# A change to a kernel

A Trainium2 kernel in raw Bass. Each change is traced through the code before it is run; then its result is given, and at the end why.

## The inputs

From the reference program:

~~~python
D_MODEL = 1024
BATCH = 1
SEQ = 1024
DEPTH = 1
DEC_BATCH = 8
DEC_SEQ = 4
PAST_LEN = 8192
PAGE_SIZE = 128
MIX_WIDTH = D_MODEL
POOL_WIDTH = MIX_WIDTH // 2
CONV_WIDTH = MIX_WIDTH - POOL_WIDTH
POOL_WINDOWS = (2, 4, 8, 16)
N_POOL_GROUPS = len(POOL_WINDOWS)
POOL_GROUP = POOL_WIDTH // N_POOL_GROUPS
POOL_STATE = max(POOL_WINDOWS) - 1
CONV_KERNEL = 31
CONV_STATE = CONV_KERNEL - 1
N_IN = POOL_WIDTH + 2 * CONV_WIDTH
PEER_HEADS = 8
PEER_KEY_DIM = 256
PEER_HALF = PEER_KEY_DIM // 2
N_KEYS = 128
N_EXPERTS = N_KEYS * N_KEYS
PEER_TOPK = 16
PEER_BLOCK = 128
N_MOD = 6
EPS = 1e-6
kernel_name = 'hybrid_pool_conformer_peer_adaln_step'
_drawn_inputs = setup_inputs
def setup_inputs(seed: int = 0) -> dict:
    key = jax.random.key(seed)
    ks = jax.random.split(key, 24)
    f32 = jnp.float32
    nrm = lambda k, shp, s: (jax.random.normal(k, shp, f32) * s).astype(f32)
    D = D_MODEL
    return {
        'x_prompt': nrm(ks[0], (BATCH, SEQ, D), 1.0),
        'x_sample': nrm(ks[1], (DEC_BATCH, DEC_SEQ, D), 1.0),
        'state_pool': nrm(ks[2], (DEPTH, DEC_BATCH, POOL_STATE, POOL_WIDTH), 1.0),
        'state_conv': nrm(ks[3], (DEPTH, DEC_BATCH, CONV_STATE, CONV_WIDTH), 0.5),
        'c_prompt': nrm(ks[4], (BATCH, D), 1.0),
        'c_sample': nrm(ks[5], (DEC_BATCH, D), 1.0),
        'w_ada': nrm(ks[6], (DEPTH, D, N_MOD * D), 0.5 * D ** -0.5),
        'b_ada': nrm(ks[7], (DEPTH, N_MOD * D), 0.02),
        'g_norm1': 1.0 + nrm(ks[8], (DEPTH, D), 0.05),
        'g_norm2': 1.0 + nrm(ks[9], (DEPTH, D), 0.05),
        'w_in': nrm(ks[10], (DEPTH, D, N_IN), D ** -0.5),
        'b_in': nrm(ks[11], (DEPTH, N_IN), 0.02),
        'w_pool': nrm(ks[12], (DEPTH, N_POOL_GROUPS, POOL_GROUP, POOL_GROUP), POOL_GROUP ** -0.5),
        'pool_scale': 1.0 + nrm(ks[13], (DEPTH, POOL_WIDTH), 0.1),
        'conv_w': nrm(ks[14], (DEPTH, CONV_KERNEL, 1, CONV_WIDTH), CONV_KERNEL ** -0.5),
        'conv_b': nrm(ks[15], (DEPTH, CONV_WIDTH), 0.02),
        'ln_g': 1.0 + nrm(ks[16], (DEPTH, CONV_WIDTH), 0.05),
        'ln_b': nrm(ks[17], (DEPTH, CONV_WIDTH), 0.02),
        'w_out': nrm(ks[18], (DEPTH, MIX_WIDTH, D), MIX_WIDTH ** -0.5),
        'b_out': nrm(ks[19], (DEPTH, D), 0.02),
        'w_query': nrm(ks[20], (DEPTH, D, PEER_HEADS * PEER_KEY_DIM), D ** -0.5),
        'sub_keys': nrm(ks[21], (DEPTH, PEER_HEADS, 2, N_KEYS, PEER_HALF), PEER_HALF ** -0.5),
        'u_table': nrm(ks[22], (DEPTH, N_EXPERTS, D), D ** -0.5),
        'v_table': nrm(ks[23], (DEPTH, N_EXPERTS, D), PEER_HEADS ** -0.5),
        'g_final': 1.0 + nrm(jax.random.fold_in(key, 99), (D,), 0.05),
    }
def setup_inputs(seed=0):
    import zlib
    import numpy as np
    out = dict(_drawn_inputs(seed))
    spreads = {}
    factors = {'g_norm2': 4.178,
     'b_in': 2.816,
     'pool_scale': 2.735,
     'conv_b': 8.0,
     'ln_g': 6.482,
     'ln_b': 21.447,
     'b_out': 6.887}
    for name, (base, spread) in spreads.items():
        noise = np.random.default_rng([zlib.crc32(name.encode()), seed]).standard_normal(out[name].shape)
        drawn = base * np.exp(spread * noise) if base else spread * noise
        out[name] = __import__('jax').numpy.asarray(drawn.astype(out[name].dtype))
    for name, factor in factors.items():
        out[name] = (out[name] * factor).astype(out[name].dtype)
    return out
~~~

## The kernel

This version passes the check below. Parts that the changes do not touch are left out, as marked.

~~~python
from contextlib import ExitStack
import concourse.bass as bass
from concourse import mybir
F32 = mybir.dt.float32
U32 = mybir.dt.uint32
ALU = mybir.AluOpType
ACT = mybir.ActivationFunctionType
AX = mybir.AxisListType.X
P = 128
D = 1024
KC = D // P
T = 1024
NB = T // P
NS = 8
TS = 4
S = NS * TS
NT = T + S
NR = 1 + NS
G = 4
WIN = [2, 4, 8, 16]
PS = 15
CK = 31
CS = CK - 1
GW = G * P
EPS = 1e-6
H = 8
K = 16
NKEY = 128
HALF = 512
CH = 4
NCH = P // CH
LAG = NCH // 2
V_LAG = LAG + 1
NSG = S // 4
PARTS = 4
PK = H * K // PARTS
PIECES = 6
HK2 = H * K // 2
NU = 6
NV = 5
RING = 3
LAST = NB - 1
SB = NB
GROUPS = [[0, 1], [2, 3, 4], [5, 6, 7, SB]]
# ... lines 45 to 51 stand in the diff
NSLOT = (NPP + 1) * NCH
DENSE = [[2, 3]]
DENSE_OF = {b: (r, q) for r, bs in enumerate(DENSE) for q, b in enumerate(bs)}
NDB = 2
DT = NDB * P
NTILE = NKEY + NDB
W_LAG = 4
VD_LAG = 6
NROUND = NKEY + VD_LAG
UNIT = 4
NUNIT = DT // UNIT
STOK = 16
NSTAGE = DT // STOK
IC = 8
NCHUNK = NKEY // IC
NUD, NVD, NGE = 4, 6, 4
MAXP = 3 * P
MAXN = MAXP + S
W_IN, W_OUT, W_Q = (2, 1, 0), (0, 1), (0, 1, 2, 3)
HK = KC // 2
def group_tiles(g):
    out = [("in", g, m, h) for m in range(3) for h in range(2)]
    out += [("out", g, n, i, h) for n in range(len(PASSES[g])) for i in range(2) for h in range(2)]
    return out + [("q", g, q, h) for q in range(PARTS) for h in range(2)]
HEAD = [t for t in group_tiles(0) if t[0] == "in"]
TAIL = [t for t in group_tiles(0) if t[0] != "in"]
TILES = [("ada", n, h) for n in range(4) for h in range(2)] + HEAD + [("ada", n, h) for n in range(4, 10) for h in range(2)]
TILES += TAIL + [("ada", n, h) for n in (10, 11) for h in range(2)]
FIRST = len(TILES)
PLACE = [0, 1, 2, 3, 4, 5, 6, 7] + [8, 10, 0, 1, 2, 3] + [6, 9, 8, 10, 0, 1, 2, 3, 6, 9, 8, 10]
PLACE += [0, 1, 2, 3] + [10, 8, 0, 1, 2, 3, 10, 0] + [1, 2, 3, 10]
for g_ in range(1, NG):
    TILES += group_tiles(g_)
TILE_NO = {t: i for i, t in enumerate(TILES)}
PLACE += [i % 2 for i in range(len(TILES) - FIRST)]
NTH = [sum(1 for j in range(i) if PLACE[j] == PLACE[i]) for i in range(len(TILES))]
BEFORE = [max([j for j in range(i) if PLACE[j] == PLACE[i]], default=None) for i in range(len(TILES))]
OUT_NO = {t: i for i, t in enumerate(t for t in TILES if t[0] == "out")}
Q_NO = {t: i for i, t in enumerate(t for t in TILES if t[0] == "q")}
def rows(b):
    return P if b < NB else S
SCORES = [(0, 0), (1, 0), (2, 0), (0, 1), (1, 1), (2, 1), (3, 0), (3, 1)]
SCORES += [(part, b) for bs in GROUPS[1:] for part in range(PARTS) for b in bs]
SCORE_NO = {x: i for i, x in enumerate(SCORES)}
TOPS = [(part, b) for b in range(NB + 1) for part in range(PARTS)]
TOP_NO = {x: i for i, x in enumerate(TOPS)}
def query_steps(g):
    out = []
    for part in range(PARTS):
        bs = GROUPS[g]
        out += [("q", part, b, 0) for b in bs] + [("q", part, bs[0], 1)]
        for a, b in zip(bs, bs[1:]):
            out += [("q", part, b, 1), ("s", part, a)]
        out.append(("s", part, bs[-1]))
    return out
def first_piece(b):
    return 0 if b < 2 else 2
def top_steps(todo):
    out = []
    for i, x in enumerate(todo):
        was = todo[i - 1:i]
        out += [("top", *x, j) for j in range(first_piece(x[1]), 1)] + [("exp", *w) for w in was]
        out += [("top", *x, j) for j in range(max(1, first_piece(x[1])), 3)] + [("nrm", *w) for w in was]
        half = [(w[1], w[0] // 2) for w in was if w[0] % 2 and w != (1, SB) and w[1] in POS_OF]
        out += [("turn", *h) for h in half] + [("turned", *h) for h in half] + [("top", *x, i) for i in (3, 4, 5)]
    b = todo[-1][1]
    if b in DENSE_OF:
        return out + [("gap", 1), ("exp", *todo[-1]), ("gap", 1), ("nrm", *todo[-1])]
    return out + [("gap", 1), ("exp", *todo[-1]), ("turn", b, 1), ("turned", b, 1), ("gap", 1), ("nrm", *todo[-1])]
def mixer_steps(g):
    bs = GROUPS[g]
    out = [("state",), ("gap", 1)] if SB in bs else []
    for i, b in enumerate(bs):
        out += ([("gap", 1)] if i >= 2 else []) + [("xn", b)] + ([("gap", 1)] if i == 1 else []) + [("x", a) for a in bs[i - 1:i]]
    out += [("gap", 1), ("x", bs[-1])]
    out += [("gap", 1)] if SB in bs else []
    out += [("in", g, m, h, c) for m in range(3) for h in range(2) for c in range(G)] + [("box", g)]
    out += [("conv", g, c, i) for c in range(G) for i in range(4)]
    out += [("pool", g, c) for c in range(G)]
    out += [("mean", g), ("gap", 1), ("centre", g), ("square", g), ("gap", 1), ("var", g), ("silu", g), ("gap", 1)]
    for n, bl in enumerate(PASSES[g]):
        out += [("out", b, n, i, h) for i in range(2) for h in range(2) for b in bl]
        out += [("gap", 1)] + [("add", b) for b in bl if b != SB]
        out += [("gap", 2), ("add", SB)] if SB in bl else []
        out += [("gap", 1)] + [("norm", b) for b in bl if b != SB]
        out += [("gap", 1)] + [("turn2", b) for b in bl if b != SB]
        if SB in bl:
            out += [("gap", 2), ("norm", SB), ("gap", 1), ("turn2", SB)]
    return out
COST = {"state": 3, "x": 1.5, "mean": 2.7, "var": 2.7, "out": 3.6, "turn2": 2, "q": 3.8, "s": 1.2, "state_out": 2}
COST_BLOCK = {"in": 0.88, "conv": 1.77, "pool": 0.45}
def lay_out():
    slots = [[] for _ in range(NSLOT)]
    load = [0] * len(slots)
    scored = {}
    def cost(i):
        if i[0] in COST_BLOCK:
            return COST_BLOCK[i[0]] * sum(rows(b) for b in GROUPS[i[1]]) / P
        return COST.get(i[0], 0) / (2 if i[0] == "q" and i[2] == SB else 1)
    def fill(items, at, room):
        last = at
        for i in items:
            if i[0] == "gap":
                at = max(at, last + i[1])
                continue
            if i[0] == "s":
                at = max(at, scored.get("last", 0) + 1)
            while load[at] >= (9 if at < LAG else room):
                if LAG <= at < NCH:
                    load[at + 1] += load[at] - room
                at += 1
            slots[at].append(i)
            load[at] += cost(i)
            last = at
            if i[0] == "s":
                scored["last"], scored[i[1:]] = at, at
                for h in range(2):
                    slots[at].append(("best", *i[1:], h))
        return at
    def spread(items, s0, s1):
        n = sum(1 for i in items if i[0] == "top")
        at, last = float(s0), s0
        for i in items:
            if i[0] == "gap":
                at = max(at, last + i[1])
                continue
            if i[0] == "top" and i[3] == first_piece(i[2]) and i[1:3] in scored:
                at = max(at, scored[i[1:3]] + 1)
            last = int(at)
            if i[0] == "turn" and (last - V_LAG) % LAG > LAG - 6:
                last = at = last + LAG - (last - V_LAG) % LAG
            slots[last].append(i)
            if i[0] == "top":
                step, left = max(s1 - at, 1) / n, PIECES - 1 - i[3]
                if i[1] == 0 and left and i[2] in POS_OF:
                    step = min(step, max(NCH * POS_OF[i[2]] - 4 - at, 0) / left) if i[2] else step
                at += step
                n -= 1
        return last
    at = 5
    for g in range(1, NG):
        steps = mixer_steps(g) + [("gap", 1)] + query_steps(g)
        if SB in GROUPS[g]:
            steps += [("state_out", s) for s in range(4)]
        at = fill(steps, at, ROOM[g])
    spread(top_steps([(part, 0) for part in range(1, PARTS)]), 0, 18)
    slots[5] += [("exp", 0, 0), ("nrm", 0, 0)]
    last = 0
# ... lines 200 to 207 stand in the diff
    at = max(s for s, todo in enumerate(steps) if any(x[0] not in pieces for x in todo)) + 2
    ends = []
    for r, bs in enumerate(DENSE):
        at = max(at, max(s for s, todo in enumerate(steps) if ("nrm", PARTS - 1, bs[-1]) in todo) + 2)
        slots[at] += [("numbers", r, q) for q in range(NDB)]
        for u in range(NUNIT):
            slots[at + u // GEN_UNITS[r]].append(("unit", r, u))
# ... lines 215 to 222 stand in the diff
    slots = [[] for _ in range(NSLOT)]
    taken = {NCH * (p + 1) + V_LAG: ("row", p) for p in range(NPP)}
    for r, at in enumerate(ends):
        for q in range(NDB):
            while any(abs(at - s) < 3 for s in taken):
                at += 1
            taken[at] = ("dense", r, q)
    for s in sorted(taken):
        slots[s].append(taken[s])
    order = [taken[s] for s in sorted(taken)] + [("row", NPP)]
    return slots, order
def build(nc, x_prompt, x_sample, state_pool, state_conv, c_prompt, c_sample, w_ada, b_ada, g_norm1, g_norm2,
          w_in, b_in, w_pool, pool_scale, conv_w, conv_b, ln_g, ln_b, w_out, b_out, w_query, sub_keys,
          u_table, v_table, g_final, y_prompt, y_sample, pool_prompt, conv_prompt, pool_sample, conv_sample):
    x1_dram = nc.dram_tensor("x1_scratch", [NT, D], F32, kind="Internal").ap()
    h2_dram = nc.dram_tensor("h2_scratch", [NB + 1, P, D], F32, kind="Internal").ap()
    mod_dram = nc.dram_tensor("mod_scratch", [12, P, P], F32, kind="Internal").ap()
    g_dram = [nc.dram_tensor(f"gates_scratch{r}", [NDB, NCHUNK, P, P // STOK, IC, STOK], F32, kind="Internal").ap() for r in range(len(DENSE))]
    with ExitStack() as ctx:
        def sb(name, shape, dt=F32):
            return ctx.enter_context(nc.sbuf_tensor(name, shape, dt))
        def sem(name):
            return ctx.enter_context(nc.semaphore(name))
        ps = [ctx.enter_context(nc.psum_tensor(f"bank{i}", [P, HALF], F32)) for i in range(8)]
        acc = ps[0:2]
        PAIR = ((2, 3), (4, 5))
        PROJ = (4, 5, 2, 3)
        ident = sb("ident", [P, P])
        mean_w = sb("mean_w", [P, P])
        ones1 = sb("ones1", [1, P])
        eps_c = sb("eps_c", [P, 1])
        sel = sb("sel", [P, S])
        iota = sb("iota", [P, K])
        inv = sb("inv", [P, G, 16])
        par = sb("par", [P, 36])
        bi, cb, lg, lb, psc, g1t = (par[:, a:z] for a, z in ((0, 12), (12, 16), (16, 20), (20, 24), (24, 28), (28, 36)))
        cw = sb("cw", [P, CK, G])
        modt = sb("modt", [P, 2, KC, NR])
        keyt = sb("keyt", [P, 2 * H, NKEY])
        wpn = sb("wpn", [P, G, P])
        wpw = sb("wpw", [P, G, P])
        gt1 = sb("gt1", [P, D])
        mod2 = sb("mod2", [P, 4, D])
        S2, A2, GT2 = range(3)
        gfin = mod2[:, 3]
        wring = sb("wring", [P, 2, HK, HALF])
        hbuf = sb("hbuf", [P, KC * MAXN])
        h1t = hbuf[:, :].rearrange("p (k n) -> p k n", k=KC)
        sq, rs = h1t[:, 0:G], h1t[:, G]
        bout = hbuf[0:1, KC * MAXN - D:KC * MAXN]
        mixt = sb("mixt", [P, 2 * G, MAXN])
        h2t = [hbuf[:, i * D:(i + 1) * D].rearrange("p (k t) -> p k t", k=KC) for i in range(3)]
        h2t.append(hbuf[:, 3 * D:3 * D + KC * S].rearrange("p (k t) -> p k t", k=KC))
        st_out = hbuf[0:S, 0:4 * GW].rearrange("p (s n) -> p s n", s=4)
        new_rows = hbuf[:, 4 * GW:4 * GW + 2 * G * S].rearrange("p (a g t) -> p a g t", a=2, g=G)
        BX = PS - 1
        box_a = mixt[:, 0:G, 0:BX + MAXP]
        box_b = hbuf[:, 0:3 * (BX + MAXP)].rearrange("p (g n) -> p g n", g=3)
        BS0, BS1 = 3 * (BX + MAXP), 3 * (BX + MAXP) + G * NS * (BX + TS)
        box_as = hbuf[:, BS0:BS1].rearrange("p (g b n) -> p g b n", g=G, b=NS)
        box_bs = hbuf[:, BS1:BS1 + 3 * NS * (BX + TS)].rearrange("p (g b n) -> p g b n", g=3, b=NS)
        zc = sb("zc", [P, G, CS + MAXP])
        zp = sb("zp", [P, G, PS + MAXP])
        zcs = sb("zcs", [P, G, NS, CS + TS])
        zps = sb("zps", [P, G, NS, PS + TS])
        dring = sb("dring", [P, 8, P])
        xr = sb("xr", [P, 2, D])
        sst = sb("sst", [P, 2, 4])
        nst = sb("nst", [P, 2, 4])
        u_ring = sb("u_ring", [P, NU, D])
        v_ring = sb("v_ring", [P, NV + 1, D])
        h2 = sb("h2", [P, 2, D])
        y = sb("y", [P, D])
        scratch = sb("scratch", [P, D])
        st = sb("st", [P, 6])
        qt = sb("qt", [P, 2, 4, P])
        s_mem = sb("s_mem", [P, 4, 4, NKEY])
        tops = sb("tops", [P, PARTS, 2, 4 * K])
        work = sb("work", [P, 2 * K * K])
        comb, comb_rep, s_rep = work[:, 0:K * K], work[:, K * K:2 * K * K], work[:, K * K:K * K + NKEY]
# ... lines 303 to 420 left out
        END_BLOCK = [POS[x[1]] if x[0] == "row" else DENSE[x[1]][x[2]] for x in END_ORDER]
        SPREAD_AT = (0, 1)
        def dots_before(s):
            return sum(1 for todo in dense[:s] for x in todo if x[0] == "round" and 0 <= x[2] - NDB - 1 < NKEY)
        def turns_before(s):
            return sum(1 for todo in steps[:s] for x in todo if x[0] == "turn")
        turned = [sum(1 for s_ in range(V_LAG + LAG * i) for step in steps[s_] if step[0] == "turn") for i in range(2 * NPP)]
        turned.append(2 * NPP + 1)
        def halves(s):
            return min(max((s - V_LAG) // LAG + 1, 0), 2 * NPP) + (s >= NPP * NCH + NSG + 2)
        def v_chunk(s):
            return divmod(s - V_LAG, NCH) if 0 <= s - V_LAG < NPP * NCH else None
# ... lines 433 to 442 left out
        TOP_MEM = {2: 4, 3: 0, 4: 1, 5: 2, 6: 3, 7: 4, SB: 0}
        def best(part, b):
# ... lines 445 to 447 left out
            m = tops[:, part] if q == 4 else s_mem[:, q].rearrange("p a m -> p (a m)").rearrange("p (r v k) -> p r v k", r=PARTS, v=2)[:, part]
# ... lines 449 to 454 left out
        def h2_cols(b):
            return h2t[3] if b == SB else h2t[GROUPS[GROUP_OF[b]].index(b)]
# ... lines 457 to 460 left out
        def prompt_cols(g):
            return P * sum(1 for b in GROUPS[g] if b < NB)
# ... lines 463 to 477 left out
        for bs in GROUPS:
            XUSE += ([("state", 0), ("state", 1)] if SB in bs else []) + [("x", b) for b in bs] + [("x1", b) for b in bs]
        XNO = {use: i for i, use in enumerate(XUSE)}
        transfers = [[] for _ in range(NSLOT)]
        for s_, todo in enumerate(steps):
            for step in todo:
# ... lines 484 to 486 left out
                elif kind == "x":
                    transfers[s_].append(("xr", XNO["x", step[1]] + 2))
                elif kind == "in" and step[2:] == (2, 1, G - 1):
                    transfers[s_].append(("bout", step[1]))
                elif kind == "add":
                    transfers[s_ + 1].append(("x1", step[1]))
                    if step[1] == LAST:
                        transfers[s_ + 1].append(("gt1",))
                elif kind == "norm":
                    transfers[s_ + 2].append(("h2", step[1]))
                    if step[1] == LAST:
                        transfers[s_ + 2].append(("mod2",))
                elif kind == "turn2" and step[1] < LAST:
                    transfers[s_ + 1].append(("xr", XNO["x1", step[1]] + 2))
                elif kind == "state_out":
                    transfers[s_ + 1].append(("state", step[1]))
        transfers[12].append(("mod",))
# ... lines 504 to 534 left out
        def _(sp):
# ... lines 536 to 539 left out
            def xr_load(i):
# ... lines 541 to 559 left out
                else:
                    src = x_prompt[0, b * P:(b + 1) * P, :] if b < NB else x_sample.rearrange("b t d -> (b t) d")
# ... lines 562 to 575 left out
            def h2_load(p):
                b = POS[p]
# ... lines 578 to 597 left out
            def ud_load(r, t):
# ... lines 599 to 601 left out
                else:
                    sp.wait_ge(h2_ps, NB + 1)
                    sp.wait_ge(x1_ready, NB + 1)
                    sp.wait_ge(s_ps, len(SCORES))
                    for i in range(2):
                        sp.wait_ge(x1_stored[i], 16 * (NB // 2 + 1 - i))
                        sp.wait_ge(h2_stored[i], 16 * (NB // 2 - i))
                if t < NDB:
                    b = DENSE[r][t]
# ... lines 611 to 615 left out
            def vd_load(r, i):
# ... lines 617 to 622 left out
                if n == 0:
                    sp.wait_ge(s_used, PARTS * (NB - 1))
# ... lines 625 to 637 left out
            def dense_transfers(*step):
# ... lines 639 to 648 left out
                elif kind == "round":
# ... lines 650 to 659 left out
            def sample_gt1():
                sp.wait_ge(x1_ready, NB)
                for r in range(NS):
                    mod_row(sp, gt1[r * TS:(r + 1) * TS, :], 2, 1 + r, TS, gt1s_in)
            def sample_mod2():
                sp.wait_ge(h2_ready, NB)
# ... lines 666 to 725 left out
            for s, todo in enumerate(transfers):
                for t in todo:
# ... lines 728 to 743 left out
                p = s // NCH
                for step in dense[s]:
                    dense_transfers(*step)
                if s % NCH == NCH - 2 and 0 < p < NPP:
                    h2_load(p + 1)
                for end in ends[s - 1] if s else []:
                    f = END_NO[end]
                    y_store(f)
                    if f < NB - 1:
                        y_load(f + 1)
            sp.wait_ge(x1_stored[SB % 2], 16 * (SB // 2 + 1))
# ... lines 755 to 758 left out
            sp.wait_ge(y_ready, NB + 1)
            for j in range(TS):
                sp.dma_start(y_sample[:, j, :], y[j * S:j * S + NS, :]).then_inc(y_stored, 16)
            sp.wait_ge(y_stored, NB * 16 + TS * 16)
            sp.wait_ge(st_stored, 16 * (4 + 2 * NS))
        @block.gpsimd
        def _(pool):
# ... lines 766 to 816 left out
            def u_fetch(b, k):
                n = b * P + k
                if k % PK == 0:
                    if b < NPP:
                        pool.wait_ge(found, TOP_NO[k // PK, POS[b]] + 1)
# ... lines 822 to 849 left out
            for p in range(NPP + 1):
                for c in range(NCH):
# ... lines 852 to 854 left out
                    if v_chunk(p * NCH + c):
                        b, vc = v_chunk(p * NCH + c)
                        for j in range(CH):
                            v_fetch(b, vc * CH + j)
# ... lines 859 to 865 left out
        def _(act):
            act.wait_ge(c_in, 32)
            act.activation(csil, csil, ACT.Silu).then_inc(csil_ready, 1)
            def diagonals(g, c, q):
                if g == NG - 1 and c == 0 and q == 0:
                    act.wait_ge(s_used, PARTS * len(GROUPS[1]))
# ... lines 872 to 881 left out
            def x_columns(b):
                act.wait_ge(xt_ps, b + 1)
                t0, n = cols(b)
                for k in range(KC):
                    if b < NB:
                        last = act.activation(h1t[:, k, t0:t0 + n], ps[pair(b)[k // 4]][:, k % 4 * P:(k % 4 + 1) * P], ACT.Identity,
                                              bias=modt[:, 0, k, 0:1], scale=modt[:, 1, k, 0:1])
                if b == SB:
# ... lines 890 to 936 left out
            def h2_columns(b):
                act.wait_ge(h2_ps, b + 1)
                for h in range(2 if b < NB else 0):
                    last = act.activation(h2_cols(b)[:, 4 * h:4 * h + 4, :], ps[pair(b)[h]][:, :].rearrange("p (a t) -> p a t", a=4), ACT.Copy)
                if b == SB:
# ... lines 942 to 949 left out
            def take_scores(part, b):
                act.wait_ge(s_ps, SCORE_NO[part, b] + 1)
                if SCORE_NO[part, b] >= 2 * PARTS + 2:
                    act.wait_ge(s_used, SCORE_NO[part, b] - 2 * PARTS - 1)
# ... lines 954 to 990 left out
            def gates_taken(r, q):
# ... lines 992 to 995 left out
                else:
                    act.wait_ge(mix_ps, NB + 1)
# ... lines 998 to 1015 left out
            def unit_out(r, u):
# ... lines 1017 to 1019 left out
                if n == 0:
                    act.wait_ge(h2_ready, NB + 1)
# ... lines 1022 to 1046 left out
            def dense_step(*step):
                if step[0] == "numbers":
                    gates_taken(*step[1:])
                elif step[0] == "unit":
                    second_keys(*step[1:])
                elif step[0] == "last":
                    unit_out(step[1], NUNIT - 1)
                else:
                    dense_round(*step[1:])
# ... lines 1056 to 1102 left out
            for part, b in SCORES[:2 * PARTS]:
# ... lines 1104 to 1108 left out
            for p in range(NPP + 1):
                for c in range(NCH):
                    if v_chunk(p * NCH + c):
                        b, vc = v_chunk(p * NCH + c)
                        h, i = divmod(vc, LAG)
# ... lines 1114 to 1120 left out
                    for end in ends[p * NCH + c]:
                        fin_root(END_NO[end])
                    for step in dense[p * NCH + c]:
                        dense_step(*step)
# ... lines 1125 to 1128 left out
                    for step in steps[p * NCH + c]:
# ... lines 1130 to 1174 left out
            fin_root(NB)
        @block.vector
        def _(dve):
# ... lines 1178 to 1206 left out
            def sample_columns():
                t0, n = cols(SB)
                dve.wait_ge(xt_taken, SB + 1)
# ... lines 1210 to 1222 left out
            def glu(g, c):
# ... lines 1224 to 1228 left out
                if SB in GROUPS[g]:
# ... lines 1230 to 1234 left out
            def boxes(g):
                dve.wait_ge(hp_ready, g * G + G)
                todo = [(box_a, box_b, zp, BX + prompt_cols(g))]
                if SB in GROUPS[g]:
                    todo.append((box_as, box_bs, zps, BX + TS))
                for a, b, z, n in todo:
# ... lines 1241 to 1276 left out
            def add_x(b):
# ... lines 1278 to 1280 left out
                if b < NB:
# ... lines 1282 to 1292 left out
            def norm(b):
                n = rows(b)
                x, h = xr_at("x1", b)[0:n], norm_tile(b)
                if b < NB:
# ... lines 1297 to 1343 left out
            def piece(part, b, i):
# ... lines 1345 to 1352 left out
                elif i == 2:
                    if b < 2:
                        key_top(part, b, 3)
                    if (part, b) == (PARTS - 1, 0):
# ... lines 1357 to 1382 left out
            def normalise(part, b):
# ... lines 1384 to 1390 left out
                if b in DENSE_OF and part == PARTS - 1:
# ... lines 1392 to 1394 left out
            def transposed_numbers(b, h):
                p = POS_OF[b]
                if b < NB:
# ... lines 1398 to 1411 left out
            def dots(b, c, j0, j1):
                if c == 0 and j0 == 0:
                    if b >= 2:
                        dve.wait_ge(h2_in, 16 * (b - 1 if b < NPP else NPP - 2 + P // S))
                for j in range(j0, j1):
# ... lines 1417 to 1444 left out
            def dense_step(*step):
                if step == ("numbers", 0, 0):
                    for a in range(P // K):
                        dve.tensor_scalar(iota_e[:, a * K:(a + 1) * K], iota[:, :], float(a * K), None, ALU.add)
                    dve.memset(one_c, 1.0)
                    dve.drain().then_inc(const_e_ready, 1)
                elif step[0] == "unit":
                    first_keys(*step[1:])
                elif step[0] == "round":
                    dense_weights(*step[1:])
            def weigh(b, h):
                if b < NPP:
                    dve.wait_ge(gel_ready, PARTS * b + 2 * h + 2)
# ... lines 1458 to 1462 left out
                else:
                    dve.wait_ge(gel_ready, PARTS * NPP + 1)
# ... lines 1465 to 1475 left out
            def finish(end):
                f = END_NO[end]
                dve.wait_ge(gfin_in, 16)
                dve.wait_ge(gt2_in, 16 if f < NB else 16 * (1 + TS))
# ... lines 1480 to 1492 left out
                dve.wait_ge(y_in, 16 * (f + 1 if f < NB else NB + TS))
# ... lines 1494 to 1534 left out
            for p in range(NPP + 1):
                for c in range(NCH):
                    todo = dense[p * NCH + c]
                    for end in ends[p * NCH + c]:
                        finish(end)
                    for j in range(CH):
                        if p < NPP or c < NSG:
                            dots(p, c, j, j + 1)
                        for step in todo[j * len(todo) // CH:(j + 1) * len(todo) // CH]:
                            dense_step(*step)
                    dve.drain()
                    for step in steps[p * NCH + c]:
# ... lines 1547 to 1554 left out
                        elif kind == "x" and step[1] == SB:
# ... lines 1556 to 1586 left out
                    if p == NPP - 1 and c == NCH - 1:
# ... lines 1588 to 1592 left out
        def _(pe):
# ... lines 1594 to 1618 left out
            def x_turned(b):
                pe.wait_ge(xn_ready, b + 1)
                n = rows(b)
                if SB in GROUPS[GROUP_OF[b]]:
# ... lines 1623 to 1625 left out
                for k in range(KC):
                    out = ps[pair(b)[k // 4]][:, k % 4 * P:(k % 4 + 1) * P] if b < NB else ps[pair(b)[0]][:, k * S:(k + 1) * S]
                    last = pe.transpose(out, xr_at("x", b)[0:n, k * P:(k + 1) * P], ident[0:n, 0:n])
                last.then_inc(xt_ps, 1)
            def project(g, m, h, c):
# ... lines 1631 to 1634 left out
                elif m == 0 and c == 0:
                    pe.wait_ge(xt_taken, GROUPS[g][-1] + 1)
                    if SB in GROUPS[g]:
# ... lines 1638 to 1646 left out
            def convolve(g, c, q0, q1):
                np = prompt_cols(g)
                if q0 == 0:
# ... lines 1650 to 1652 left out
                    if SB in GROUPS[g]:
# ... lines 1654 to 1656 left out
                for q in range(q0, q1):
                    pe.wait_ge(diag_ready, batch_no(g, c, q) + 1)
                    for j in range(4 * q, min(4 * q + 4, CK)):
                        last = pe.matmul(ps[2 + c % 2][:, 0:np], diag_at(g, c, j), zc[:, c, j:j + np], start=(j == 0), stop=(j == CK - 1))
                        if SB in GROUPS[g]:
# ... lines 1662 to 1664 left out
            def pool_out(g, c):
# ... lines 1666 to 1669 left out
                if SB in GROUPS[g]:
# ... lines 1671 to 1677 left out
                if SB in GROUPS[g]:
# ... lines 1679 to 1717 left out
            def h2_turned(b):
                pe.wait_ge(h2_ready, b + 1)
                for k in range(KC):
                    if b < NB:
# ... lines 1722 to 1740 left out
            def scores(part, b):
# ... lines 1742 to 1747 left out
                for a in range(4):
                    if b < NB:
# ... lines 1750 to 1755 left out
            def numbers(b, h, s):
                p = POS_OF[b]
                pe.wait_ge(found, TOP_NO[2 * h + 1, b] + 1)
                if b + h:
                    pe.wait_ge(eidt_ready, 2 * p + h if b < NB else 2 * p)
# ... lines 1761 to 1764 left out
                if b < NB:
# ... lines 1766 to 1792 left out
                i = 2 * b + h
                pe.wait_ge(act_ready, i + 1)
                if dots_before(s):
                    pe.wait_ge(ge_ready, dots_before(s))
                pe.wait_ge(eidt_ready, turned[i])
                if i:
                    pe.wait_ge(act_taken, i)
                if b < NPP:
                    for a in range(2):
                        last = pe.matmul(ps[6][a * HK2:(a + 1) * HK2, P:2 * P], act_w[:, h * HK2:(h + 1) * HK2], ident[:, :], start=True, stop=True)
                    last.then_inc(act_ps, 1)
                else:
                    pe.matmul(ps[6][:, P:P + S], act_w[:, :], sel[:, :], start=True, stop=True).then_inc(act_ps, 1)
            def gates_turned(r, q):
                n = NDB * r + q
                pe.wait_ge(numbers_ready, n + 1)
                if n == 0:
                    pe.wait_ge(s_taken, len(SCORES))
                    pe.wait_ge(qt_ready, len(SCORES))
                    pe.wait_ge(st_ready, 4)
                elif q == 0:
                    pe.wait_ge(ut_ready, 2 * NTILE * r)
                    pe.wait_ge(dacc_free, NDB * r)
                else:
                    pe.wait_ge(gates_ready, n)
                for x in range(3):
                    last = pe.transpose(ps[7][:, x * P:(x + 1) * P], dn[:, q, x], ident[:, :])
                last.then_inc(gates_ps, 1)
            def unit(r, u):
                n = r * NUNIT + u
                pe.wait_ge(oh_i_ready, n + 1)
                pe.wait_ge(oh_j_ready, n + 1)
                if n >= 4:
                    pe.wait_ge(unit_taken, n - 3)
                for i in range(UNIT):
                    last = pe.matmul(ps[2 + n % 4][:, i * P:(i + 1) * P], oh_j[:, n % 2, i], oh_i[:, n % 2, i], start=True, stop=True)
                last.then_inc(unit_ps, 1)
            def tile_turned(n, h):
                if h == 0:
                    pe.wait_ge(ud_in[n % NUD], 16 * (n // NUD + 1))
                if n + h:
                    pe.wait_ge(ut_ready, 2 * n + h)
                for a in range(4):
                    last = pe.transpose(ps[7][:, a * P:(a + 1) * P], ud[n % NUD][:, (4 * h + a) * P:(4 * h + a + 1) * P], ident[:, :])
                last.then_inc(ut_ps, 1)
            def dense_values(r, i, q):
                n = r * NKEY + i
                if q == 0:
                    pe.wait_ge(vd_in[n % NVD], 16 * (n // NVD + 1))
                    pe.wait_ge(wd_ready, n + 1)
                    if n == 0:
                        pe.wait_ge(unit_taken, NUNIT)
                    elif i == 0:
                        pe.wait_ge(unit_taken, NUNIT * (r + 1))
                for h in range(2):
                    last = pe.matmul(ps[2 + 2 * q + h][:, :], ge[:, n % NGE, q * P:(q + 1) * P], vd[n % NVD][:, h * HALF:(h + 1) * HALF],
                                     start=(i == 0), stop=(i == NKEY - 1))
                last.then_inc(vd_ps, 1)
            def dense_dots(r, i, s):
                n = r * NKEY + i
                pe.wait_ge(act_taken, halves(s))
                pe.wait_ge(eidt_ready, turns_before(s))
                pe.wait_ge(ut_ready, 2 * (r * NTILE + NDB + i + 1))
                if n:
                    pe.wait_ge(ge_ready, n)
                for k in range(KC):
                    last = pe.matmul(ps[6][:, DT:2 * DT], ut[i % 2][:, k * P:(k + 1) * P], ht[:, k, :], start=(k == 0), stop=(k == KC - 1))
                last.then_inc(a_ps, 1)
            def dense_round(r, m, s):
                for h in range(2):
                    if m < NTILE:
                        tile_turned(r * NTILE + m, h)
                    if 0 <= m - VD_LAG < NKEY:
                        dense_values(r, m - VD_LAG, h)
                if 0 <= m - NDB - 1 < NKEY:
                    dense_dots(r, m - NDB - 1, s)
            def dense_step(s, *step):
                if step[0] == "numbers":
                    gates_turned(*step[1:])
                elif step[0] == "unit":
# ... lines 1873 to 1887 stand in the diff
                        pe.wait_ge(landed, 16 * (times + 1))
                    for h in range(2):
                        for j in (j0, j0 + 1):
                            n = b * P + 4 * c + j
                            last = pe.matmul(acc[h][j * S:(j + 1) * S, :], act_x[:, i % 2, j, a:a + S],
                                             v_place(n)[0][:, h * HALF:(h + 1) * HALF], start=(c == 0), stop=(c == n_rows - 1))
                            if h:
                                last.then_inc(v_free, 1)
            pe.wait_ge(const_ready, 1)
            pe.wait_ge(csil_ready, 1)
            for k in range(KC):
                last = pe.transpose(ps[7][:, k * NR:(k + 1) * NR], csil[:, k * P:(k + 1) * P], ident[0:NR, 0:NR])
            last.then_inc(ct_ps, 1)
            pe.wait_ge(ct_ready, 1)
            modulation(0)
            pe.wait_ge(par_in, 16 * 7)
            pe.transpose(ps[6][:, 0:36], prow, ident[0:36, 0:36])
            pe.transpose(ps[6][:, P:P + CK * G], cwrow, ident[0:CK * G, 0:CK * G]).then_inc(par_ps, 1)
            modulation(1)
            modulation(2)
            pe.wait_ge(par_ready, 1)
            modulation_turned(0)
            modulation_turned(1)
            for b in GROUPS[0]:
                x_turned(b)
            modulation(3)
            modulation_turned(2)
            modulation_turned(3)
            for m in range(3):
                for h in range(2):
                    for c in range(G):
                        project(0, m, h, c)
            modulation(4)
            modulation(5)
            for c in range(PE_CONV):
                convolve(0, c, 0, NQ)
            keys_turned(0)
            keys_turned(1)
            for n in range(6, 10):
                modulation(n)
            keys_turned(2)
            keys_turned(3)
            for c in range(G):
                pool_out(0, c)
            mean(0)
            variance(0)
            for b, i in ((0, 0), (0, 1), (1, 0)):
                for h in range(2):
                    mix(b, 0, i, h)
            for part, b in SCORES[:2 * PARTS]:
                if part == 0:
                    h2_turned(b)
                for h in range(2):
                    query(part, b, h)
                scores(part, b)
                if (part, b) == (0, 0):
                    for h in range(2):
                        mix(1, 0, 1, h)
            modulation(10)
            modulation(11)
            for p in range(NPP + 1):
                for c in range(NCH):
                    todo = dense[p * NCH + c]
                    if p == NPP and c == NSG + 2:
                        weights(NPP, 0, p * NCH + c)
                    if v_chunk(p * NCH + c):
# ... lines 1954 to 1964 stand in the diff
                        kind = step[0]
                        if kind == "state":
                            states_turned()
                        elif kind == "x":
                            x_turned(step[1])
                        elif kind == "in":
                            project(*step[1:])
                        elif kind == "conv":
                            convolve(step[1], step[2], 2 * step[3], 2 * step[3] + 2)
                        elif kind == "pool":
                            pool_out(*step[1:])
                        elif kind == "mean":
                            mean(step[1])
                        elif kind == "var":
                            variance(step[1])
                        elif kind == "out":
                            mix(*step[1:])
                        elif kind == "turn2":
                            h2_turned(step[1])
                        elif kind == "q":
                            query(*step[1:])
                        elif kind == "s":
                            scores(*step[1:])
                        elif kind == "turn":
                            numbers(*step[1:], p * NCH + c)
                        elif kind == "state_out":
                            states_out(step[1])
            for c in range(NSG):
                tokens(NPP, c)
_INS = ['x_prompt', 'x_sample', 'state_pool', 'state_conv', 'c_prompt', 'c_sample', 'w_ada', 'b_ada', 'g_norm1', 'g_norm2',
        'w_in', 'b_in', 'w_pool', 'pool_scale', 'conv_w', 'conv_b', 'ln_g', 'ln_b', 'w_out', 'b_out', 'w_query', 'sub_keys',
        'u_table', 'v_table', 'g_final']
_OUTS = [(1, T, D), (NS, TS, D), (1, 1, PS, GW), (1, 1, CS, GW), (1, NS, PS, GW), (1, NS, CS, GW)]
def kernel(**inputs):
    import numpy as _np
    import concourse.bacc as _bacc
    from concourse import mybir as _mybir
    from concourse.bass_utils import run_bass_kernel_spmd as _run
    nc = _bacc.Bacc("TRN2", target_bir_lowering=False, num_devices=1)
    arrays, args = {}, []
    for name in _INS:
        a = _np.ascontiguousarray(inputs[name])
        arrays[f"in_{name}_dram"] = a
        args.append(nc.dram_tensor(f"in_{name}_dram", a.shape, _mybir.dt.from_np(a.dtype), kind="ExternalInput").ap())
    for i, shape in enumerate(_OUTS):
        args.append(nc.dram_tensor(f"out_{i}_dram", shape, _mybir.dt.float32, kind="ExternalOutput").ap())
    build(nc, *args)
    r = _run(nc, [arrays], core_ids=[0])
    return tuple(r.results[0][f"out_{i}_dram"] for i in range(len(_OUTS)))
~~~

## The check

Each version is built for the chip and then run in the instruction-level simulator with its race detector on. The run must end, and the outputs must be finite and agree with the reference within bounds. A version can fail by a data race, a semaphore race, a deadlock, NaN or inf, wrong values, a read of memory that it has not written, or a refusal by the build. The simulator fills memory that was never written with NaN and refuses most reads of bytes that still belong to an earlier tile. The race detector takes semaphore waits and drains, with what follows from them, as order. Queue order serves between TensorE's matmuls and transposes, except in the row-tile case below; on another engine it does not order a compute instruction's write after an earlier compute instruction's read, whatever the distance. It also counts as data races, when nothing orders them, two engines on one PSUM bank and 32-partition quadrant, reads included; two matmuls from different row tiles of one tiling mode into one bank and quadrant; and two Pool instructions in which different Q7 cores both read or both write the same 16 partitions, the cores being counted from each operand's start partition. A wait on an engine's compute instruction covers its earlier compute instructions. Most reads of SBUF or PSUM bytes last written under another tensor's name are refused, padding included.

## Change 1, to the kernel above

~~~diff
--- before.py
+++ after.py
@@ -45,7 +45,7 @@
 NG = len(GROUPS)
 GROUP_OF = {b: g for g, bs in enumerate(GROUPS) for b in bs}
 PASSES = [[bs[i:i + 2] for i in range(0, len(bs), 2)] for bs in GROUPS]
-ROOM = [None, 12, 13]
+ROOM = [None, 8, 8]
 POS = [0, 1, 4, 5, 6, 7, SB]
 NPP = len(POS) - 1
 POS_OF = {b: p for p, b in enumerate(POS)}
@@ -200,8 +200,8 @@
     for b, (s0, s1) in TOP_SLOTS.items():
         last = spread(top_steps([(part, b) for part in range(PARTS)]), max(last, s0), s1)
     return slots
-TOP_SLOTS = {1: (20, 30), 2: (36, 47), 3: (47, 57), 4: (55, 72), 5: (80, 96), 6: (98, 122), 7: (122, 152), SB: (152, NSLOT - NCH - 4)}
-GEN_UNITS, ROUNDS = (6,), (2,)
+TOP_SLOTS = {1: (20, 30), 2: (40, 50), 3: (50, 60), 4: (58, 80), 5: (96, 114), 6: (114, 130), 7: (130, 156), SB: (156, NSLOT - NCH - 6)}
+GEN_UNITS, ROUNDS = (6,), (1.6,)
 def lay_out_dense(steps):
     slots = [[] for _ in range(NSLOT)]
     pieces = {"exp", "nrm", "top", "turn", "turned"}
@@ -215,8 +215,8 @@
         at += (NUNIT - 1) // GEN_UNITS[r] + 1
         slots[at].append(("last", r))
         for m in range(NROUND):
-            slots[at + m // ROUNDS[r]].append(("round", r, m))
-        at += (NROUND - 1) // ROUNDS[r] + 1
+            slots[at + int(m / ROUNDS[r])].append(("round", r, m))
+        at += int((NROUND - 1) / ROUNDS[r]) + 1
         ends.append(at)
     return slots, ends
 def lay_out_ends(ends):
@@ -1873,15 +1873,15 @@
                     unit(*step[1:])
                 elif step[0] == "round":
                     dense_round(*step[1:], s)
-            def tokens(b, c, pairs=(0, 2)):
+            def tokens(b, c):
                 i, r = c // 8, c % 8
-                if r == 0 and 0 in pairs:
+                if r == 0:
                     pe.wait_ge(x_ready, 4 * b + i + 1)
-                if c == 0 and b and 0 in pairs:
+                if c == 0 and b:
                     pe.wait_ge(acc_free, b)
                 n_rows = NCH if b < NPP else NSG
                 a = XB + 31 * r - 8 * (i % 2)
-                for j0 in pairs:
+                for j0 in (0, 2):
                     for j in (j0, j0 + 1):
                         n = b * P + 4 * c + j
                         _, landed, times = v_place(n)
@@ -1954,11 +1954,7 @@
                         b, vc = v_chunk(p * NCH + c)
                         if vc % LAG == 0:
                             weights(b, vc // LAG, p * NCH + c)
-                        tokens(b, vc, (0,))
-                        for step in todo[:len(todo) // 2]:
-                            dense_step(p * NCH + c, *step)
-                        tokens(b, vc, (2,))
-                        todo = todo[len(todo) // 2:]
+                        tokens(b, vc)
                     for step in todo:
                         dense_step(p * NCH + c, *step)
                     for step in steps[p * NCH + c]:
~~~

### Trace

1. The diff, hunk by hunk.
 - `ROOM` goes from 12, 13 to 8, 8. It bounds the PE load per slot in `fill` for groups 1 and 2 from slot `LAG` on, so it moves mixer, query and score steps on PE, ACT and DVE, and SP's transfers with them.
 - `TOP_SLOTS` moves the top-k windows of blocks 2 to 7 and SB. These windows place `top`, `exp`, `nrm`, `turn` and `turned` (semaphores `found`, `eidt_ready` among others).
 - `ROUNDS` goes from 2 to 1.6 dense rounds per slot. `lay_out_dense` uses `int(m / ROUNDS[r])`.
 - `tokens` loses `pairs`. It touches `acc` (banks 0, 1), `x_ready`, `acc_free`, `landed` and `v_free`.
 - In the PE loop `tokens(b, vc)` is issued whole, and all dense steps of the slot follow it.

2. Constants. `CH=4` and `NCH=32`, so `LAG=16` and `V_LAG=17`. `POS=[0,1,4,5,6,7,SB]` gives `NPP=6` and `NSLOT=7*32=224`. `GROUPS` has three entries, so `ROOM[1]` and `ROOM[2]` are the only ones read and the list is long enough. `POS_OF` is 4→2, 5→3, 6→4, 7→5, so those blocks own slots from 64, 96, 128 and 160.

3. `tokens`. Before, the two calls covered j0=0 and j0=2, with the waits on `x_ready` and `acc_free` only in the first. Now one call does `for j0 in (0, 2)` with both waits first. Matmul order within `acc` is unchanged: j = 0,1 for h=0, then h=1, then 2,3. Each j writes its own 32 rows of both banks, and `v_free` rises once per j as before. Dense rounds touch banks 2 to 5, 6 and 7, never 0 or 1. Could putting the dense steps later make a cycle? `tokens` for j=2,3 waits on V rows that Pool fetches, and neither printed version ties those rows to the same slot's dense round. No fault is visible here.

4. `fill` for group 1, room 8, from slot 5. xn 2 and 3 go at 5, x 2 at 6, x 4 at 8. The 24 `in` steps at 2.64 run from 8 to 14, and the 16 `conv` steps at 5.31 from 14 to 23. `mean` is at 24, `var` at 26, the first `out` pass at 27 to 30, `turn2` of 2 and 3 at 33, `turn2` of 4 at 37. Queries start at 38. Scores of part 0 fall at 39, 40, 41, and the last, (3,4), at 53.

5. `fill` for group 2, from 53. `state` is at 53, x SB at 58, `in` (2.86 each, three a slot) at 59 to 66, `conv` (two a slot) at 67 to 74, `mean` at 75, `var` at 77. The first `out` pass is at 78 to 80, and the second at 83 to 85. `turn2` of 7 is at 90 and of SB at 93. Queries start at 94: three q steps at 94, three at 95. The score of (0,5) needs the second-half queries of 5 and 6 before it, and lands at 96. The last score and the four `state_out` land near 114.

6. Dense layout. `at` is about 116. The 64 units at 6 a slot fill 116 to 126, and `last` is at 127. Rounds m = 0..133 go to 127 + int(m/1.6), that is 127 to 210, and `at` becomes 211. `lay_out_ends` pushes it past 209 to 212 and 215, under 224, so no index leaves the lists. Rounds now run past slot 202, where `weights(NPP, 0, ...)` stands. `halves(s)` adds 1 there and asks for 13. Whether ACT or DVE takes that half before it needs those dots lies in omitted lines, so this stays open.

7. Top windows against their users. Block 1 is at (20, 30), before slot 32. Block 4 begins at 58 or a little later. `spread` shrinks the steps of part 0 with `max(NCH * POS_OF[i[2]] - 4 - at, 0) / left`, which aims at slot 60, before 64. Block 6's window opens at 114, aiming at 124, before 128. Block 7's window opens at 130 and SB's at 156, before 160 and 192 respectively.

8. Block 5 now has `(96, 114)`; before, it had `(80, 96)`. `spread` is called with `max(last, s0)`, so `at` is at least 96. With step 5's score at 96, `at = max(at, scored[i[1:3]] + 1)` makes it 97. The deadline expression gives max(96-4-97, 0) = 0, so the step becomes 0. That packs the pieces of part 0 into slot 97 but cannot move them earlier. Even if the hand count in step 5 is off, `s0` alone keeps them at 96 or later.

9. Does anything need that result before? The DVE loop at p=3, c=0 (slot 96) runs `dots(p, c, j, j + 1)` for the four j, then `dve.drain()`, and only then `for step in steps[p * NCH + c]`. So `dots(3, 0, 0, 1)` precedes every piece of block 5 in DVE program order, whether the pieces are at 96 or 97.

10. Where do the U rows of those dots come from? Pool's `u_fetch(b, k)` with b=3, k=0 has `k % PK == 0` (PK=32) and runs `pool.wait_ge(found, TOP_NO[k // PK, POS[b]] + 1)`. `TOPS` is ordered by block and then part, so `TOP_NO[0, 5]` = 20 and the wait is for 21. Blocks 0 to 4 supply 5*4 = 20 tops. The 21st is (0, 5), whose `top` steps are DVE `piece` calls at slot 96 or 97, after the dots.

11. Could `found` be raised earlier by something else? The value counts finished tops, and PE's `numbers` reads it the same way (`TOP_NO[2 * h + 1, b] + 1`). The indices of (0,5) need scores that PE issues only in slot 96. An early increment would leave the gather without its indices. The wait inside `dots` for the fetched row is in omitted lines, but rows in `u_ring` come by Pool's DMA, and the Trainium skill's DMA page says only the full completion semaphore shows that the data landed. A reader of the ring therefore has to wait on it.

12. The cycle: DVE stops in `dots(3, 0, 0, 1)` for row n = 3*128. Pool stops before issuing that fetch, with `found` at 20. `found` can reach 21 only from DVE steps behind the stopped dots. Before the change, the pieces of part 0 aimed at slot 92, ahead of slot 96, which let the fetch through. The DVE queue is strict FIFO, so no later piece can pass the waiting one.

13. Weighing. The `tokens` rewrite and the fractional rounds show no fault in the printed lines. The late dense rounds around slot 202 stay open, but the run does not get that far. Block 5's window opening at its own first dots slot is certain on every schedule, so the forecast is a circular wait among DVE and Pool at slot 96.

Verdict before the run: it deadlocks (chance of passing: 4 in 100).

### Result

The version deadlocked.

~~~text
DeadlockException: Deadlock detected!
simulate(): machine quiescent with 13 timeline(s) still parked — deadlock:
  Core 0: PL waits for DVE, DVE waits for PL.
  Core 0: PL is stuck at I-3944 (EventSemaphore, just before kernel.py:827): found (Sem209) is 20 and must be >= 21. DVE I-13760 (Drain, just before kernel.py:1420) would add 1, but comes 139 instructions after I-13617, where DVE is stuck; 15 more instructions would add to it.
  Core 0: DVE is stuck at I-13617 (CustomDveAnt, kernel.py:1420): u_in0 (Sem129) is 1024 and must be >= 1040. PL I-3947 (DMACopy, kernel.py:827) would add 16, but comes 2 instructions after I-3944, where PL is stuck; 74 more instructions would add to it.
  Core 0: ACT is stuck at I-8506 (EventSemaphore
~~~

## Trying a fix

Steps 8 to 12: PL's found 20 against 21 and DVE's u_in0 1024 against 1040 (row 384) are that cycle. ROOM[2] scores (0, 5) at 96 and TOP_SLOTS[5] also opens at 96, so both must move; neither alone restores a window before slot 96.

~~~diff
--- before.py
+++ after.py
@@ -46,5 +46,5 @@
 GROUP_OF = {b: g for g, bs in enumerate(GROUPS) for b in bs}
 PASSES = [[bs[i:i + 2] for i in range(0, len(bs), 2)] for bs in GROUPS]
-ROOM = [None, 8, 8]
+ROOM = [None, 8, 13]
 POS = [0, 1, 4, 5, 6, 7, SB]
 NPP = len(POS) - 1
@@ -201,5 +201,5 @@
         last = spread(top_steps([(part, b) for part in range(PARTS)]), max(last, s0), s1)
     return slots
-TOP_SLOTS = {1: (20, 30), 2: (40, 50), 3: (50, 60), 4: (58, 80), 5: (96, 114), 6: (114, 130), 7: (130, 156), SB: (156, NSLOT - NCH - 6)}
+TOP_SLOTS = {1: (20, 30), 2: (40, 50), 3: (50, 60), 4: (58, 80), 5: (80, 114), 6: (114, 130), 7: (130, 156), SB: (156, NSLOT - NCH - 6)}
 GEN_UNITS, ROUNDS = (6,), (1.6,)
 def lay_out_dense(steps):
~~~

By hand count group 2's queries start at 87 and (0, 5) is scored at 88, so its pieces run at 89 to 92, before dots at 96. Later parts precede slots 104, 112 and 120. Dense rounds then end near 200, before weights at 202. Group 2's denser slots and dense work beginning near 106 could expose a hidden wait or race in left-out lines, and the margin of four slots is small; that keeps the chance moderate. Chance of passing: 77 in 100.

The patched version passed the check.

The passing run bears out the circular wait and the two edits together; the patched version was not run on a chip. The patch cures the fault and adds no wait. It gives up the change's `ROOM[2]` of 8 and the opening of block 5's window at 96. Neither line was tested alone, so the need for `ROOM[2]`, and whether 13 could be lower, rests on the hand count of slots.

## Why change 1 failed

In one slot the DVE loop runs `dots` before the `steps` that hold the pieces. A block's part 0 therefore has to finish in a slot before the block's first dots slot. This follows from the printed loops and Pool's wait on `found`.

Before the change, an earlier window start and score slot left room for the deadline term in `spread`. That term shortens steps but never moves a start.

A chip would hang too: the Trainium skill's hang page names unsatisfiable semaphore waits as a cause, and its PSUM page calls the VectorE queue strict FIFO.

The trace in hindsight. The forecast before the run of change 1 was right. Steps 8 to 12 decided it, and they hold.

Step 11 used the hand-laid score slot from step 5. No message confirms that slot, and the cycle needs only `s0`. The patch does lean on the count, since it moves the score as well. Step 11 also left the row wait in `dots` to omitted lines, and the message supplies it as `u_in0`.

Step 6's doubt about dense rounds after slot 202 is not reached in the failing run. By the hand count the patched version ends its rounds near 200, so its pass likely does not settle that doubt. The merged `tokens` of step 3 and the rounds at 1.6 a slot stay as the change wrote them, and the patched version passes in the simulator.

To carry over. When a static schedule's windows move, compare each producer's earliest slot with the first slot of the consumer whose fetch waits on it. The earliest slot is the latest of the window's start, the slot where the window laid out before it ends (`max(last, s0)`), and the slot after the producer's own input. Include the order inside a slot, since a deadline that only shortens steps cannot undo a late start.
